# A change to a kernel

A Trainium2 kernel in raw Bass. Each change is traced through the code before it is run; then its result is given, and at the end why.

## The inputs

From the reference program:

~~~python
D_MODEL = 1024
BATCH = 1
SEQ = 512
DEPTH = 1
HEAD_DIM = 64
FOX_HEADS = 8
NSA_HEADS = 8
NSA_KV_HEADS = 2
CMP_BLOCK = 32
CMP_STRIDE = 16
CMP_HIDDEN = 256
SLC_BLOCK = 64
SLC_TOPK = 16
WINDOW = 512
Q_BLOCK = 128
N_GROUPS = 4
EXPERTS_PER_GROUP = 4
N_EXPERTS = N_GROUPS * EXPERTS_PER_GROUP
TOP_K_IN_GROUP = 2
D_EXPERT = 512
RMS_EPS = 1e-6
NEG_INF = -1e30
FORCE_SCORE = 1e4
FOX_W = FOX_HEADS * HEAD_DIM
NSA_W = NSA_HEADS * HEAD_DIM
NSA_KV_W = NSA_KV_HEADS * HEAD_DIM
IN_COLS = (FOX_W, FOX_W, FOX_W, FOX_HEADS,
           NSA_W, NSA_KV_W, NSA_KV_W, NSA_KV_W, NSA_KV_W, NSA_KV_W, NSA_KV_W, 3 * NSA_HEADS,
           D_MODEL, D_MODEL)
D_IN = sum(IN_COLS)
GRID_W = 64
EPS = 1e-6
NEG_INF_2 = -1e30
NA_HEADS = 8
NA_HEAD_DIM = 64
NA_WIN_H = 8
NA_WIN_W = 16
NA_QBLOCK_W = 16
NA_BAND_W = NA_QBLOCK_W + NA_WIN_W
NA_WIDTH = NA_HEADS * NA_HEAD_DIM
MLA_HEADS = 8
MLA_QK_NOPE = 64
MLA_QK_ROPE = 32
MLA_V_DIM = 64
MLA_Q_LORA = 256
MLA_KV_LORA = 128
MLA_QBLOCK = 128
def setup_inputs(seed=0):
    out = dict(first_inputs(seed))
    for name, value in second_inputs(seed + 1).items():
        if name != "x":
            out[name + "_2"] = value
    return out
def setup_inputs(seed=0):
    import zlib
    import numpy as np
    out = dict(_drawn_inputs(seed))
    spreads = {}
    factors = {'fox_q_g': 8.0,
     'fox_k_g': 4.316,
     'nsa_q_g': 8.0,
     'nsa_k_g': 7.517,
     'cmp_k_pos': 2.889,
     'b_group': 2.86,
     'b_router': 8.0,
     'mla_q_norm_g_2': 2.893,
     'ffn2_post_g_2': 3.368}
    for name, (base, spread) in spreads.items():
        noise = np.random.default_rng([zlib.crc32(name.encode()), seed]).standard_normal(out[name].shape)
        drawn = base * np.exp(spread * noise) if base else spread * noise
        out[name] = __import__('jax').numpy.asarray(drawn.astype(out[name].dtype))
    for name, factor in factors.items():
        out[name] = (out[name] * factor).astype(out[name].dtype)
    return out
~~~

## The kernel

This version passes the check below. Parts that the changes do not touch are left out, as marked.

~~~python
import numpy as np
P = 128
T, D = 512, 1024
NT = T // P
KD = D // P
H, DH = 8, 64
NE, NG, EPG, FE = 16, 4, 4, 512
NSLOT_BLOCKS = (2 * T + NE * (P - 1)) // P
F = 2816
NF = F // P
NCMP = 31
NEG = -1e30
STATIC = NE - 1
LAG = 2
# ... lines 15 to 68 left out
def weight_units(w):
# ... lines 70 to 84 left out
    for n, lo in enumerate((0, 512, 1024, 1544, 2056)):
# ... lines 86 to 90 left out
    for k, n in enumerate(("cmp_k_w1", "cmp_v_w1")):
# ... lines 92 to 114 left out
    for n, (lo, hi) in enumerate(((0, 512), (512, 1024), (1536, 1952), (1024, 1536))):
# ... lines 116 to 120 left out
    for k in range(2):
        for hf in range(2):
            unit([(0, 512, chunks(w["w_out_2"][0], 4 * k, 4 * k + 4, 512 * hf, 512 * hf + 512))],
                 "o2_psum", 8 * k + 4 * hf + 4)
# ... lines 125 to 128 left out
UNITS = HALF + (HALF + 1) // 2
AT_MID = AT_FFN1 + 2 * UNITS
AT_FFN2 = AT_MID + 14
# ... lines 132 to 139 left out
    plan, at = [], 0
    for d in range(4 * NT + 12 * NT):
        n = 2 if d < 4 * NT or (d - 4 * NT) % 12 < 8 else 4
        plan.append(items[at:at + n])
        at += n
    assert at == len(items)
    return plan
FILL = fill_plan()
MLA_AT = 4 * NT
# ... lines 149 to 159 stand in the diff
    from concourse import mybir
    f32, i32, f32r = mybir.dt.float32, mybir.dt.int32, mybir.dt.float32r
    ALU, ACT, AX = mybir.AluOpType, mybir.ActivationFunctionType, mybir.AxisListType
    ds = bass.ds
    def sb(name, shape, dt=f32):
        return nc.alloc_sbuf_tensor(name, shape, dt)
# ... lines 166 to 169 left out
    rstd = sb("rstd", [P, 32])
# ... lines 171 to 177 left out
    X_AT, H_AT, G_AT, RAW_AT, HT_AT, A_AT = 0, 4096, 8192, 10240, 22528, 30720
    LO_AT, HI_AT, AR = RAW_AT + 4096, RAW_AT + 8192, 17808
    areas = []
    for name, at, end in (("xarea", X_AT, H_AT), ("harea", H_AT, G_AT), ("garea", G_AT, RAW_AT), ("warea", RAW_AT, HT_AT),
                          ("tarea", HT_AT, A_AT), ("arena", A_AT, A_AT + AR)):
# ... lines 183 to 205 left out
    xres, hn, gain = whole(X_AT, NT, D), whole(H_AT, NT, D), whole(G_AT + D, D)
# ... lines 207 to 212 left out
        at, width = CONSTS[name]
# ... lines 214 to 223 left out
    zk, sq = hn[:, 0:2, :].rearrange("p a b -> p (a b)").rearrange("p (t n) -> p t n", t=NT), \
        hn[:, 2:4, :].rearrange("p a b -> p (a b)").rearrange("p (t n) -> p t n", t=NT)
# ... lines 226 to 239 left out
    gain_col = {k: small[:, 561 + 8 * n:569 + 8 * n] for n, k in enumerate((0, 2, 3, 4))}
    late = {k: small[:, 546 + 4 * (n % 3):550 + 4 * (n % 3)] for n, k in enumerate((0, 2, 3, 4))}
# ... lines 242 to 254 left out
        at, width = LISTS[name]
# ... lines 256 to 273 left out
    mla_block = {(kind, p): of_pair[p][k] for p in range(4) for k, kind in enumerate(("qn", "qr", "kn"))}
# ... lines 275 to 281 left out
    o2_part = carve(4096, NT, D)
    psum = nc.alloc_psum_tensor("psum", [P, 8, 512], f32)
    ps = [psum[:, i, :] for i in range(8)]
# ... lines 285 to 287 left out
    names = """rows_in0 rows_in1 rows_in2 rows_in3 early0 early1 early2 early3 ident_in const_in col_in0 cols_late moe0 moe1 moe2 moe3 moe4 moe5 moe6 moe7 moe8 moe9 moe10 moe11
# ... lines 289 to 291 left out
        raw0 raw1 split_hi split_lo unit_done
# ... lines 293 to 295 left out
        tab_psum fox_tab na_tab mla_tab score_psum scored expd recd scaled scaled_dve pt_psum pt_ready pv_psum o_high o_evac o_sq
# ... lines 297 to 299 left out
        ff_silu gated hid_high ff_hid fd_psum f_evac
        z2_psum z2_evac rpb_moved xrev_in band_in cn_ready cn_psum ct_ready ct_low
        mla_psum mla_act mla_dve sq_added late_ready nrm_psum o2_psum o2_first out_dma""".split()
# ... lines 303 to 306 left out
    def moe_unit(b, i):
# ... lines 308 to 314 left out
        elif i >= 6:
# ... lines 316 to 341 left out
    def split_high(u, i=0):
        act = nc.scalar
        sem, value = unit_in(u)
        act.wait_ge(sem, value + (i * 16))
        if u >= 2:
            unit_through(act, u - 2, i)
        act.activation(w_hi[:, u % 2, :], raw_of(u), ACT.Copy).then_inc(s["split_hi"], 1)
    def split_low(u, i=0):
        dve = nc.vector
        dve.wait_ge(s["split_hi"], i + (u + 1))
        dve.tensor_tensor(w_lo[:, u % 2, :], raw_of(u), w_hi[:, u % 2, :].bitcast(f32), ALU.subtract)\
            .then_inc(s["split_lo"], 1)
# ... lines 354 to 363 left out
        for dims, at, from_dims, from_at in pieces:
            ins = act.activation(view(w_hi[:, u % 2, :], dims, at), view(raw_of(u), from_dims, from_at), ACT.Copy)
        ins.then_inc(s["split_hi"], 1)
    def latent_low(u, pieces):
        dve = nc.vector
        dve.wait_ge(s["split_hi"], u + 1)
        for dims, at, from_dims, from_at in pieces:
            ins = dve.tensor_tensor(view(w_lo[:, u % 2, :], dims, at), view(raw_of(u), from_dims, from_at),
                                    view(w_hi[:, u % 2, :].bitcast(f32), dims, at), ALU.subtract)
        ins.then_inc(s["split_lo"], 1)
# ... lines 374 to 381 left out
    def make_phase(name):
        units, steps, groups = [], [], []
# ... lines 384 to 387 left out
        for pair in range(len(heads) // 2):
            kind = heads[2 * pair][0]
            both = [heads[2 * pair + e_][1] for e_ in range(2)]
            for h in both:
                groups.append(dict(kind=kind, h=h, first=len(steps) // 2))
            branches = {"fox": ("fox",), "nsa": ("slc", "win", "cmp"), "na": ("na",), "mla": ("mla",)}[kind]
            for br in branches:
# ... lines 395 to 398 left out
                for i in range(NT):
                    for e_, h in enumerate(both):
# ... lines 401 to 413 left out
                        elif br == "cmp":
# ... lines 415 to 417 left out
                        elif kind == "na":
# ... lines 419 to 427 left out
                        steps.append(st)
                if br == "cmp":
                    for e_, h in enumerate(both):
                        pv.append((e_, vcmp[:, 64 * (h // 4):64 * (h // 4) + 64], (0, 0, T), (0, T), False, True))
                elif kind == "na":
                    for b in range(4):
                        for j in range(2):
                            for e_, h in enumerate(both):
                                pv.append((e_, Vband[:, b, 512 * j + 64 * h:512 * j + 64 * h + 64], (j + 2 * (pair % 2), P * b, P * b + P),
                                           (P * b, P * b + P), j == 0, j == 1))
                else:
                    for j in range(NT):
                        for e_, h in enumerate(both):
# ... lines 441 to 446 left out
            for h in range(2):
                groups[-1 - h]["end"] = len(steps)
        return dict(name=name, units=units, steps=steps, groups=groups,
                    tab={"first": [tab[:, k, :] for k in range(4)], "second": tab2}[name], n_pairs=len(heads) // 2)
    phases = [make_phase("first"), make_phase("second")]
    n_steps = n_units = n_pairs = 0
    for ph in phases:
        ph.update(n0=n_steps, u0=n_units, p0=n_pairs)
        n_steps += len(ph["steps"])
        n_units += len(ph["units"])
        n_pairs += ph["n_pairs"]
    alone = len(phases[0]["steps"])
# ... lines 459 to 464 left out
        return table[:, st["shift"]:st["shift"] + st["keys"]]
    def tables_at(ph, d):
        if ph["name"] == "second":
            yield from TABLE_ROUND.get(d, ())
            return
        for g, group in enumerate(ph["groups"]):
# ... lines 471 to 478 stand in the diff
        return [(0, n)] if n <= 256 else [(0, n // 2), (n // 2, n)]
    def attend_pe(pe, ph, table=None, fill=None):
        steps, units, n0, u0 = ph["steps"], ph["units"], ph["n0"], ph["u0"]
        rounds = len(steps) // 2
        if table and ph["name"] == "first":
            table(0)
            table(1)
        for d in range(rounds + LAG):
# ... lines 487 to 489 left out
            for m in range(2 * (d - LAG), 2 * (d - LAG) + 2):
                if 0 <= m:
                    st = steps[m]
                    if n0 + m >= 2:
                        pe.wait_ge(s["pt_ready"], n0 + m - 1)
                    pe.wait_ge(*scaled(n0 + m))
                    bank, pbuf = ps[2 + st["e"]], st["pb"][:, (n0 + m) % 4, :]
                    for j, (c0, rows) in enumerate(st["blocks"]):
                        mm = nc.tensor.transpose(bank[0:rows, P * j:P * j + P], pbuf[:, c0:c0 + rows], ident)
                    mm.then_inc(s["pt_psum"], 1)
            if d < rounds:
                two = steps[2 * d:2 * d + 2]
                if n0 + 2 * d >= 2:
                    pe.wait_ge(s["scored"], n0 + 2 * d)
# ... lines 504 to 519 left out
                            mm = nc.tensor.matmul(ps[st["e"]][:, a:b], st["rot"][0], st["rot"][1][:, a:b], start=False, stop=True)
                            if b == n:
                                mm.then_inc(s["score_psum"], 1)
                if mask:
                    for st in two:
                        nc.tensor.matmul(ps[st["e"]][:, n - P:n], mask_r[:, 0, :], mask_r[:, 1, :], start=False, stop=True)\
# ... lines 526 to 535 stand in the diff
                    pe.wait_ge(*mla_evac(MLA_JOBS.index(("v", NT - 1))))
                if unit["opens"] and pair >= 2:
                    pe.wait_ge(s["o_evac"], pair - 1)
                bank = ps[4 + pair % 2]
                for e_, lhsT, (j, a, b), (c, d_), start, stop in unit["pv"]:
                    mm = nc.tensor.matmul(half(bank, e_)[:, c:d_], lhsT, PT[0:lhsT.shape[0], e_, j, a:b], start=start, stop=stop)
                mm.then_inc(s["pv_psum"], 1)
    def attend_dve(dve, ph, evac, table=None, fill=None, opening=None):
        steps, n0 = ph["steps"], ph["n0"]
        rounds = len(steps) // 2
# ... lines 546 to 554 left out
        for d in range(rounds + LAG):
# ... lines 556 to 560 left out
            for m in range(2 * d, 2 * d + 2):
                if m < len(steps):
                    st = steps[m]
# ... lines 564 to 571 left out
                    nc.vector.tensor_tensor_reduce(
                        out=st["pb"][:, (n0 + m) % 4, 0:n], in0=ps[st["e"]][:, 0:n], in1=bias_of(ph, st), scale=st["scale"],
                        scalar=3e38, op0=ALU.add, op1=ALU.min, accum_out=nmax[:, k:k + 1]).then_inc(s["scored"], 1)
                if n0 >= alone and m % 2 == 0 and 0 <= m - 1 < len(steps):
                    recip(m - 1)
                    k = (n0 + m - 1) % 8
                    p = steps[m - 1]["pb"][:, (n0 + m - 1) % 4, 0:steps[m - 1]["keys"]]
                    dve.wait_ge(s["recd"], n0 + m)
                    nc.vector.tensor_scalar(p, p, rr[:, k:k + 1], None, ALU.mult).then_inc(s["scaled_dve"], 1)
                if 0 <= m - 1 < len(steps) and (n0 < alone or m % 2):
# ... lines 582 to 585 left out
            if fill:
                fill(d)
    def attend_act(act, ph, evac, table=None, fill=None, split=None):
        steps, n0, u0 = ph["steps"], ph["n0"], ph["u0"]
        rounds = len(steps) // 2
# ... lines 591 to 593 left out
        for d in range(rounds + LAG):
# ... lines 595 to 597 left out
            if fill:
                fill(d)
            for m in range(2 * (d - LAG), 2 * (d - LAG) + 2):
                if 0 <= m:
                    st = steps[m]
                    u = u0 + st["u"]
                    act.wait_ge(s["pt_psum"], n0 + m + 1)
                    if st["first"] and u >= 1:
                        act.wait_ge(s["pv_psum"], u - 1 if ph["name"] == "second" and 1 <= st["u"] < 4 else u)
                    nj, rows = len(st["blocks"]), st["rows"]
                    src = ps[2 + st["e"]][0:rows, 0:P * nj].rearrange("p (j q) -> p j q", j=nj)
                    nc.scalar.activation(PT[0:rows, st["e"], st["j0"]:st["j0"] + nj, st["dst"]:st["dst"] + P], src, ACT.Copy)\
                        .then_inc(s["pt_ready"], 1)
            for m in range(2 * d, 2 * d + 2):
                if m < len(steps):
                    st = steps[m]
                    act.wait_ge(s["scored"], n0 + m + 1)
# ... lines 615 to 625 left out
    def attend_pool(pool, ph, between=None):
        steps, n0 = ph["steps"], ph["n0"]
        for m, st in enumerate(steps):
# ... lines 629 to 640 left out
    first, second = phases
# ... lines 642 to 644 left out
    def mla_jobs(d):
        return [j for j in (2 * (d - JOBS_AT), 2 * (d - JOBS_AT) + 1) if 0 <= j < len(MLA_JOBS)]
    def fill_unit(job):
        kind, j = job
        per, at = {"ga": (2, AT_MIX), "fu": (4, AT_MIX + 4), "gb": (2, AT_MIX + 6), "nu": (4, AT_MIX + 10)}[kind]
# ... lines 650 to 657 left out
    assert ENDS[("ga", 4)] > 4 * NT + LAG - 1
    def free_tab(eng, ph, g):
        if g >= 4:
            eng.wait_ge(s["scored"], ph["n0"] + ph["groups"][g - 4]["end"])
# ... lines 662 to 666 left out
    with block, nc.allow_non_contiguous_dma(reason="gains of heads and outputs, a column each"):
        @block.sync
        def _(sp):
# ... lines 670 to 672 left out
            def feed(u):
                if u >= EARLY + RAW:
                    sp.wait_ge(s["split_lo"], u - RAW + 1)
# ... lines 676 to 695 left out
            sp.wait_ge(s["pt_psum"], len(first["steps"]))
# ... lines 697 to 702 left out
            def expert_unit(b, i, e):
# ... lines 704 to 707 left out
                elif not isinstance(n, int):
# ... lines 709 to 722 left out
            for b in range(1, STATIC):
                for i in range(6):
                    n = moe_unit(b, i)[0]
                    if n in (4, 5):
                        sp.wait_ge(s["split_lo"], AT_OUT + n - 1)
                    if n == 6:
                        for t in range(NT):
                            sp.wait_ge(s["hn_ready"], t + 1)
                            sp.dma_start(Xn[t * P:(t + 1) * P, :], hn[:, t, :]).then_inc(s["xn_out"], 16)
# ... lines 732 to 753 left out
            def ffn_half(g, name, at, behind=None):
                gu, first_chunk, u0 = w[name + "_w_gu_2"][0], HALF * g, at + UNITS * g
                def gate_up_unit(v, i):
                    u = u0 + v
                    sp.wait_ge(s["split_lo"], i + (u - RAW + 1))
# ... lines 759 to 778 left out
            for u in range(AT_MID, AT_FFN2):
                feed(u)
                if u == AT_MID + 9:
                    for r in range(4):
                        if r % 2 == 0:
                            sp.wait_ge(s["z2_evac"], 6 + r)
                        for b, band in enumerate((0, 8, 24, 32)):
# ... lines 786 to 797 left out
        def _(pool):
# ... lines 799 to 810 left out
            def premultiplied(n):
                pool.wait_ge(s["gain_in"], 16 * (n + 1))
                pool.wait_ge(s["sumsq"], 4 * (1 + 2 * n) + 1)
                nc.gpsimd.tensor_tensor(hn[:, 0, :], hn[:, 0, :], gain, ALU.mult).then_inc(s["premul_pool"], 1)
# ... lines 815 to 817 left out
            for k, name in enumerate(("fox_q_g", "fox_k_g", "nsa_q_g", "nsa_k_g")):
                for a in (0, 64):
                    pool.dma_start(gcol[a:a + 64, k:k + 1], w[name].rearrange("a d -> d a")).then_inc(s["head_gain_in"], 16)
            for k, name in enumerate(("cmp_k_pos", "cmp_v_pos")):
# ... lines 822 to 826 left out
            for k, name in enumerate(("cmp_k_w2", "cmp_v_w2")):
# ... lines 828 to 832 left out
            for k, name in enumerate(("na_out_norm_g_2", "mla_out_norm_g_2")):
# ... lines 834 to 838 left out
            for g, last in enumerate((4, 8, 16, 24)):
# ... lines 840 to 912 left out
                pool.wait_ge(s["o_sq"], pairs)
                nc.gpsimd.tensor_tensor(sq_sum[k], sq_sum[k], sq_new[k], ALU.add).then_inc(s["sq_added"], 1)
            def between(m):
                if m == 24:
                    pool.wait_ge(s["tab_psum"], 2 * H)
                    nc.gpsimd.memset(zero_tab, 0.0).then_inc(s["mla_tab"], 1)
# ... lines 919 to 925 stand in the diff
            load_gain(3)
            premultiplied(3)
        @block.tensor
        def _(pe):
            def keep_busy(bank, n, cols=512):
                for _ in range(n):
# ... lines 932 to 944 left out
            def to_features(k, ready=None):
                for t in range(NT):
                    pe.wait_ge(s["hn_ready"], t + 1)
                    for half_ in range(2):
                        for c in range(4):
                            mm = nc.tensor.transpose(ps[2 * t + half_][:, P * c:P * c + P],
                                                     hn[:, t, P * (4 * half_ + c):P * (4 * half_ + c) + P], ident)
# ... lines 952 to 954 left out
            def project(n, cols):
                for h in range(2):
                    u = 2 * n + h
                    pe.wait_ge(s["split_lo"], u + 1)
# ... lines 959 to 980 left out
            def heads_to_features(src, free):
                for p_, (sem, value) in enumerate(free):
# ... lines 983 to 998 left out
            def compressed(kv, h):
                u = AT_COMPRESS + 2 * kv + h
                pe.wait_ge(s["split_lo"], u + 1)
# ... lines 1002 to 1052 left out
            def fill_chunk(job, c):
# ... lines 1054 to 1057 left out
                if c == 0:
                    pe.wait_ge(s["split_lo"], u + 1)
                    if kind == "ga" and j == 0:
                        pe.wait_ge(s["fox_tab"], 2)
                    elif kind == "ga" and 1 <= j <= 4:
                        pe.wait_ge(s["gate_scaled"], j)
                    elif kind == "ga" and j == 5:
                        pe.wait_ge(s["fox_tab"], H)
                    elif kind == "ga" and j >= 6:
                        pe.wait_ge(s["gate_scaled"], j - 1)
                    elif kind == "fu":
                        pe.wait_ge(s["o_evac"], 4)
                        pe.wait_ge(*((s["gate_scaled"], 7 + j) if j < 2 else (s["mixed"], j - 1)))
                    elif kind == "gb":
                        pe.wait_ge(*((s["mixed"], 7 + j) if j < 2 else (s["gate_scaled"], 8 + j - 1)))
                    elif kind == "nu":
                        pe.wait_ge(s["o_evac"], 8)
# ... lines 1075 to 1080 left out
            def fill(m):
                for job, c in FILL[m]:
                    fill_chunk(job, c)
                if m == 0:
                    compressed_features(1)
                    pe.wait_ge(s["kcn_ready"], 1)
                    for g in range(2):
                        mm = nc.tensor.transpose(ps[5][:, 64 * g:64 * g + NCMP], kcn[:, P * g:P * g + P],
                                                 ident[0:NCMP, 0:NCMP])
                    mm.then_inc(s["kcn_psum"], 1)
                if m == 1:
                    compressed_rows(1)
                    pe.wait_ge(s["kct_ready"], 1)
                    pe.wait_ge(s["vcmp_ready"], 1)
            attend_pe(pe, first, fox_table, fill)
# ... lines 1096 to 1098 left out
            pe.wait_ge(s["pt_ready"], len(first["steps"]))
            for k in range(4):
                u = AT_OUT + k
                pe.wait_ge(s["split_lo"], u + 1)
                for m in range(8):
                    t, hf = divmod(m, 2)
# ... lines 1105 to 1108 left out
                    for c in (2 * k, 2 * k + 1):
                        mm = products(ps[m], hT_hi[:, c, P * t:P * t + P], hT_lo[:, c, P * t:P * t + P],
                                      *weights(u, 1024 * (c % 2) + 512 * hf, 512), c == 0, c == KD - 1)
# ... lines 1112 to 1170 left out
            def down(b, first_unit):
# ... lines 1172 to 1174 left out
                for i in range(2):
                    n = moe_unit(b + 1, first_unit + i)[0]
                    for c in (2 * i, 2 * i + 1):
                        pe.wait_ge(s["moe_lo"], 2 * n + (c % 2 + 1))
                        for hf in range(2):
                            at = 1024 * (c % 2) + 512 * hf
                            mm = products(ps[4 + hf], HT_hi[:, c, :], HT_lo[:, c, :], w_hi[:, i % 2, at:at + 512],
# ... lines 1182 to 1200 left out
            def ffn_half(g):
# ... lines 1202 to 1204 left out
                def gate_up_unit(v, i=0):
                    u = u0 + v
                    pe.wait_ge(s["split_lo"], i + (u + 1))
                    if v >= 2:
                        pe.wait_ge(s["ff_hid"], i + (base + v - 1))
                    elif g % 2:
                        pe.wait_ge(s["f_evac"], evac - 8 + 2 * v + 2)
# ... lines 1212 to 1226 left out
                for j in range(0, HALF, 2):
                    u = u0 + HALF + j // 2
                    n = min(2, HALF - j)
                    pe.wait_ge(s["split_lo"], u + 1)
                    if j == 0 and g % 2:
                        pe.wait_ge(s["f_evac"], evac)
                    elif j == 0:
# ... lines 1234 to 1238 left out
                    for m in (4, 5, 6, 7, 0, 1, 2, 3) if j == 0 else range(8):
                        t, hf = divmod(m, 2)
                        if j == 0 and m == 0:
                            pe.wait_ge(s["ff_hid"], base + HALF)
                        for c in range(j, j + n):
                            col = 512 * (n * hf + c - j)
# ... lines 1245 to 1254 left out
            pe.wait_ge(s["f_evac"], 16)
# ... lines 1256 to 1259 left out
            for n in range(2):
                for h in range(2):
                    u = AT_MID + 2 * n + h
                    pe.wait_ge(s["split_lo"], u + 1)
# ... lines 1264 to 1286 left out
            def latent(r, h):
                u = AT_MID + 4 + h
                if r == 0:
                    pe.wait_ge(s["split_lo"], u + 1)
# ... lines 1291 to 1298 left out
                elif r == NT - 1:
                    mm.then_inc(s["unit_done"], 1)
            def values(r, h):
                u = AT_MID + 6 + h
                if r == 0:
                    pe.wait_ge(s["split_lo"], u + 1)
# ... lines 1305 to 1312 left out
                elif r == NT - 1:
# ... lines 1314 to 1324 left out
            def mla_job(j):
                kind, p = MLA_JOBS[j]
                bank, q_u, kv_u = ps[6 + j % 2], AT_MID + 8, AT_MID + 9
# ... lines 1328 to 1332 left out
                pe.wait_ge(s["split_lo"], (q_u if kind in ("qn", "qr") else kv_u) + 1)
# ... lines 1334 to 1337 left out
                elif kind == "kn":
# ... lines 1339 to 1343 left out
            def norm_sums(k):
                pe.wait_ge(s["sq_added"], 2 * k + 2)
                pe.wait_ge(s["o_sq"], 4 * k + 4)
                for t in range(NT):
                    for i, a in enumerate((sq_sum[k], sq_new[k])):
# ... lines 1349 to 1351 left out
            def out_product(bank, k, hf, t, cs):
                u, (high, low) = AT_MID + 10 + 2 * k + hf, o2[k]
                for c in cs:
                    mm = products(bank, high[:, c, P * t:P * t + P], low[:, c, P * t:P * t + P],
                                  *weights(u, 512 * c, 512), c == 0, c == 3)
                return mm
            def out_job(i):
                hf, t = divmod(i, NT)
                if t == 0:
                    pe.wait_ge(s["split_lo"], AT_MID + 10 + hf + 1)
                if i == 0:
                    pe.wait_ge(s["o_evac"], 12)
                if i == 1:
                    pe.wait_ge(s["late_ready"], 1)
                if i >= 2:
                    pe.wait_ge(s["o2_first"], i - 1)
                out_product(ps[6 + i % 2], 0, hf, t, range(4)).then_inc(s["o2_psum"], 1)
            def second_fill(d):
# ... lines 1370 to 1376 left out
                elif d < 8:
# ... lines 1378 to 1380 left out
                    pe.wait_ge(s["z2_first"], 8)
                    na_table(3)
                if d == 8:
                    pe.wait_ge(s["z2_evac"], 8)
                    for g in (6, 7):
                        na_table(g)
# ... lines 1387 to 1417 stand in the diff
            ffn_half(2)
            ffn_half(3)
        @block.scalar
        def _(act):
            steps_done, roots = counter(), counter()
            def chained(ins):
# ... lines 1424 to 1438 left out
            def squares(k, tiles):
                for t in tiles:
                    if k:
                        act.wait_ge(s["res_ready"], 4 * (k - 1) + t + 1)
                    nc.scalar.activation(hn[:, t, :], xres[:, t, :], ACT.Square, accum_out=ss[:, t:t + 1])\
                        .then_inc(s["sumsq"], 1)
            def norm_squares(k):
                warm()
                squares(k, range(NT))
                root(rstd[:, 0:NT])
# ... lines 1449 to 1468 left out
            def post_squares(evacuated):
                warm()
                for t in range(NT):
                    act.wait_ge(s["f_evac"], evacuated(t))
                    nc.scalar.activation(arena[:, t * D:t * D + D], hn[:, t, :], ACT.Square, accum_out=ss[:, t:t + 1])\
                        .then_inc(s["sumsq"], 1)
                root(rstd[:, 0:NT])
            split_high(0)
            raw_high(0)
            split_high(1)
# ... lines 1479 to 1485 left out
            def z_copy(n, dst, cols):
                split_high(2 * n + 2)
# ... lines 1488 to 1496 left out
                split_high(2 * n + 3)
# ... lines 1498 to 1500 left out
            root(rstd[:, 0:32])
            z_copy(1, zs[1], 512)
            root(rstd[:, 0:32])
            z_copy(2, vf, 512)
            z_copy(3, zs[2], 512)
            root(rstd[:, 0:32])
# ... lines 1507 to 1512 left out
            root(rstd[:, 0:16])
# ... lines 1514 to 1518 left out
            for kv in range(2):
                split_high(AT_COMPRESS + 2 + kv)
# ... lines 1521 to 1523 left out
                else:
                    split_high(AT_MIX)
                act.wait_ge(s["cmp_psum"], kv + 1)
                nc.scalar.activation(hid[:, kv, :], ps[kv][0:62, 0:256], ACT.Gelu_apprx_tanh).then_inc(s["gelu_done"], 1)
            root(rstd[0:NCMP, 0:2])
            split_high(AT_MIX + 1)
# ... lines 1530 to 1534 left out
            def pair_high(ph, dst, gains_=None):
                def evac(u):
# ... lines 1537 to 1541 left out
                    by_band = ph is second and pair < 4
# ... lines 1543 to 1545 left out
                    if ph is second:
# ... lines 1547 to 1556 left out
            def fill(m):
                for job, end in ENDS.items():
                    kind, j = job
                    if end == m - 1 and kind in ("ga", "gb"):
                        t_ = (tan_a if kind == "ga" else tan_b)[j]
                        act.wait_ge(s["gate_scaled"], j + 1 + (0 if kind == "ga" else 8))
                        nc.scalar.activation(t_, t_, ACT.Tanh, scale=0.5)\
                            .then_inc(s["tan_done"], 1)
            def split(m):
                for u in split_at.get(m, []):
                    split_high(u)
            attend_act(act, first, pair_high(first, lambda pair: oT[pair // 4][0][:, pair % 4, :]), fox_table, fill, split)
            for j in range(8):
                act.wait_ge(s["mix_sum"], j + 1)
                nc.scalar.activation(hT_hi[:, j, :], mixtmp[:, j % 2, :], ACT.Copy).then_inc(s["mix_high"], 1)
                if j in (3, 7):
                    split_high(AT_OUT + j // 4)
            for k in range(2, 4):
                split_high(AT_OUT + k)
# ... lines 1576 to 1623 left out
            split_high(AT_FFN1)
            split_high(AT_FFN1 + 1)
            late_features(2)
            def ffn_half(g):
                base = HALF * g
                u0 = (AT_FFN1, AT_FFN1 + UNITS, AT_FFN2, AT_FFN2 + UNITS)[g]
                def chunk(v, i=0):
# ... lines 1631 to 1635 left out
                    split_high(u0 + v + 2, i)
# ... lines 1637 to 1643 left out
                for v in range(HALF + 2, UNITS):
                    split_high(u0 + v)
                if g < 3:
                    split_high(u0 + UNITS)
                if g % 2 == 0:
                    for m in range(8):
                        t, hf = divmod(m, 2)
                        act.wait_ge(s["fd_psum"], 8 * g + m + 1)
                        nc.scalar.activation(hn[:, t, 512 * hf:512 * hf + 512], ps[m], ACT.Identity,
                                             scale=late[(2, 4)[g // 2]][:, t:t + 1]).then_inc(s["f_evac"], 1)
                    split_high(u0 + UNITS + 1)
# ... lines 1655 to 1657 left out
            split_high(AT_MID + 1)
            late_features(3)
            for n in range(2):
                split_high(AT_MID + 2 * n + 2)
                if n == 0:
                    row_copy(3, ps[7])
                split_high(AT_MID + 2 * n + 3)
            def second_opening(d):
                for r in {3: (0, 1), 4: (2, 3)}.get(d, ()):
# ... lines 1667 to 1669 left out
                for n, r in {7: ((0, 0), (1, 2)), 8: ((2, 1), (3, 3))}.get(d, ()):
# ... lines 1671 to 1673 left out
                for c in {9: (0, 1), 10: (2, 3)}.get(d, ()):
# ... lines 1675 to 1682 left out
            def second_closing(d):
                if d in (2, 4):
                    split_high(AT_MID + 5 + d // 2)
                if d == 5:
                    root(rstd[:, 16:24])
                if d == 6:
# ... lines 1689 to 1698 stand in the diff
            split_high(AT_FFN2)
            post_squares(lambda t: 16 + 4 + t + 1)
            split_high(AT_FFN2 + 1)
            late_features(4)
            ffn_half(2)
            ffn_half(3)
            post_squares(lambda t: 32 + 2 * t + 2)
        @block.vector
        def _(dve):
# ... lines 1708 to 1719 left out
            def row_rstd():
                norms[0] += 1
                dve.wait_ge(s["sumsq"], 4 * norms[0])
                variance(rstd[:, 0:NT], ss[:, 0:NT], D).then_inc(s["var_ready"], 1)
                inverse_root(rstd[:, 0:NT])
            def norm_rows():
                row_rstd()
                dve.wait_ge(s["gain_in"], 16)
                for t in range(NT):
                    V.scalar_tensor_tensor(out=hn[:, t, :], in0=xres[:, t, :], scalar=rstd[:, t:t + 1], in1=gain,
# ... lines 1730 to 1746 left out
            def premultiply(t):
                dve.wait_ge(s["gain_in"], 16 * (gains_used[0] + 1))
                dve.wait_ge(s["sumsq"], 4 * norms[0] + t + 1)
                V.tensor_tensor(hn[:, t, :], hn[:, t, :], gain, ALU.mult).then_inc(s["premul"], 1)
            def post_norm(factor, done=()):
# ... lines 1752 to 1756 left out
                V.tensor_scalar(rstd[:, 0:NT], ss[:, 0:NT], f2 / D, f2 * 1e-6, ALU.mult, ALU.add).then_inc(s["var_ready"], 1)
                premultiply(NT - 1)
                inverse_root(rstd[:, 0:NT])
                n = gains_used[0]
                for t in range(NT):
                    dve.wait_ge(*((s["premul"], 3 * (n - 1) + t) if t else (s["premul_pool"], n)))
                    V.scalar_tensor_tensor(out=xres[:, t, :], in0=hn[:, t, :], scalar=rstd[:, t:t + 1], in1=xres[:, t, :],
# ... lines 1764 to 1773 left out
            split_low(0)
            raw_low(0)
            split_low(1)
            late_root(0)
            split_low(2)
# ... lines 1779 to 1783 left out
            def head_norm(g):
# ... lines 1785 to 1791 left out
                variance(rstd[:, 0:n], ss[:, 0:n], DH).then_inc(s["var_ready"], 1)
                inverse_root(rstd[:, 0:n])
                if g < 3:
                    z = zs[g].rearrange("p t (h d) -> p (t h) d", d=DH)
                    V.tensor_tensor(z, z, rstd[:, 0:32].unsqueeze(2).to_broadcast([P, 32, DH]), ALU.mult)\
                        .then_inc(s["head_ready"], 1)
                else:
                    out_ = zk.rearrange("p t (s two d) -> p t s two d", two=2, d=DH)
                    r = rstd[:, 0:16].rearrange("p (t s) -> p t s", t=NT)
# ... lines 1801 to 1813 left out
            split_low(3)
            chained(V.tensor_scalar(gcol[64:128, 2:3], gcol[64:128, 2:3], 2.0, None, ALU.mult))
            head_norm(0)
            split_low(4)
            split_low(5)
            head_copy(0)
            head_norm(1)
            split_low(6)
            split_low(7)
            head_copy(1)
            split_low(8)
            split_low(9)
            head_norm(2)
            split_low(10)
            head_copy(2)
            split_low(11)
# ... lines 1830 to 1844 left out
            split_low(12)
# ... lines 1846 to 1851 left out
            split_low(13)
# ... lines 1853 to 1860 left out
            split_low(AT_COMPRESS + 2)
# ... lines 1862 to 1867 left out
            split_low(AT_COMPRESS + 3)
# ... lines 1869 to 1874 left out
            split_low(AT_MIX)
# ... lines 1876 to 1879 left out
            variance(rstd[0:NCMP, 0:2], ss[0:NCMP, 0:2], DH).then_inc(s["var_ready"], 1)
            inverse_root(rstd[0:NCMP, 0:2])
            for two in range(2):
                ins = V.tensor_tensor(kcn.rearrange("p (g two d) -> p g two d", g=2, two=2)[:, :, two, :],
                                      kcs.rearrange("p (g d) -> p g d", g=2),
                                      rstd[0:NCMP, 0:2].unsqueeze(2).to_broadcast([NCMP, 2, DH]), ALU.mult)
            ins.then_inc(s["kcn_ready"], 1)
            split_low(AT_MIX + 1)
# ... lines 1888 to 1896 left out
            def pair_low(ph, dst, gains_=None):
                def evac(u):
                    unit = ph["units"][u]
                    pair = unit["pair"]
                    high, low = (a.bitcast(f32) if i == 0 else a for i, a in enumerate(dst(pair)))
                    i = ps[4 + (ph["p0"] + pair) % 2]
                    dve.wait_ge(s["o_high"], ph["p0"] + pair + 1)
                    by_band = ph is second and pair < 4
# ... lines 1905 to 1909 left out
                    elif by_band:
# ... lines 1911 to 1916 left out
                    ins.then_inc(s["o_evac"], 1)
                return evac
            def fill(m):
                compressed_rest(m)
                for (kind, j), end in ENDS.items():
                    if end == m - 1 and kind == "fu":
                        dve.wait_ge(s["fill_psum"], 8 + j + 1)
                        dve.wait_ge(s["tan_done"], j + 1)
                        V.scalar_tensor_tensor(out=tan_a[j], in0=tan_a[j], scalar=1.0, in1=ps[fill_bank((kind, j))],
                                               op0=ALU.add, op1=ALU.mult).then_inc(s["mixed"], 1)
                for u in split_at.get(m, []):
                    split_low(u)
# ... lines 1929 to 1991 left out
            for k, oh in enumerate((oh1, oh2)):
# ... lines 1993 to 2091 left out
            split_low(AT_FFN1)
            split_low(AT_FFN1 + 1)
# ... lines 2094 to 2104 left out
            def ffn_half(g):
                base = HALF * g
                u0 = (AT_FFN1, AT_FFN1 + UNITS, AT_FFN2, AT_FFN2 + UNITS)[g]
                def chunk(v, i=0):
# ... lines 2109 to 2118 left out
                    split_low(u0 + v + 2, i)
# ... lines 2120 to 2124 left out
                for v in range(HALF + 2, UNITS):
                    split_low(u0 + v)
                if g % 2 == 0:
                    split_low(u0 + UNITS)
                    split_low(u0 + UNITS + 1)
                else:
                    for m in range(8):
                        t, hf = divmod(m, 2)
                        part = hn[:, t, 512 * hf:512 * hf + 512]
                        dve.wait_ge(s["fd_psum"], 8 * g + m + 1)
                        V.scalar_tensor_tensor(out=part, in0=ps[m], scalar=late[(2, 4)[g // 2]][:, t:t + 1], in1=part,
                                               op0=ALU.mult, op1=ALU.add).then_inc(s["f_evac"], 1)
# ... lines 2137 to 2139 left out
            split_low(AT_MID)
            raw_low(3)
            split_low(AT_MID + 1)
            late_root(3)
            def na_table(g):
                dve.wait_ge(s["tab_psum"], H + g + 1)
                free_tab(dve, second, g)
                src = ps[TABLE_BANK[g]][:, 0:384].rearrange("p (j u) -> p j u", j=8)
                for v, off_ in enumerate((0, 8, 16)):
# ... lines 2149 to 2152 left out
            for n in range(2):
                split_low(AT_MID + 2 * n + 2)
# ... lines 2155 to 2169 left out
                if n == 0:
                    split_low(AT_MID + 3)
# ... lines 2172 to 2179 left out
            def second_opening(d):
                for c in {9: (0, 1), 10: (2,)}.get(d, ()):
                    dve.wait_ge(s["ct_ready"], c + 1)
                    V.tensor_tensor(cT_lo[:, c, :], ps[6 + c % 2], cT_hi[:, c, :].bitcast(f32), ALU.subtract).then_inc(s["ct_low"], 1)
                for j in mla_jobs(d - 1):
                    kind, p = MLA_JOBS[j]
                    if kind not in BY_ACT:
                        dve.wait_ge(s["mla_psum"], j + 1)
                        if kind == "qr":
                            dve.wait_ge(s["const_in"], 48)
                            ins = V.tensor_tensor(mla_block[kind, p], ps[6 + j % 2], rope_t, ALU.mult)
                        else:
                            ins = V.tensor_copy(vm[:, p, :], ps[6 + j % 2])
# ... lines 2193 to 2201 stand in the diff
                    hf, t = divmod(i, NT)
                    dve.wait_ge(s["o2_psum"], i + 1)
                    V.tensor_scalar(o2_part[:, t, 512 * hf:512 * hf + 512], ps[6 + i % 2], rstd[:, 24 + t:25 + t], None, ALU.mult)\
                        .then_inc(s["o2_first"], 1)
            def late_variance(k):
                dve.wait_ge(s["nrm_psum"], k + 1)
                roots_at = 24 + 4 * k
                variance(rstd[:, roots_at:roots_at + 4], ps[7][:, 4 * k:4 * k + 4], 512).then_inc(s["var_ready"], 1)
                V.memset(nmax[:, 0:1] if k else ss[:, 31:32], 0.0).then_inc(s["late_ready"], 1)
            def second_closing(d):
                for u in {0: (5,), 3: (6,), 5: (7,)}.get(d, ()):
                    split_low(AT_MID + u)
                for t in {3: (0, 1), 4: (2, 3)}.get(d, ()):
                    dve.wait_ge(s["z2_evac"], t + 1)
                    for k, (a, b_) in enumerate(((0, 256), (256, 384))):
# ... lines 2217 to 2219 left out
                if d == 4:
                    chained(variance(rstd[:, 16:20], ss[:, 16:20], 256))
                    variance(rstd[:, 20:24], ss[:, 20:24], 128).then_inc(s["var_ready"], 1)
                    cos3, sin3 = (c_(n).rearrange("p (t f) -> p t f", t=NT) for n in ("cos", "sin"))
                    rope(z3[:, :, 384:400], z3[:, :, 400:416], cos3, sin3)
                if d == 6:
                    inverse_root(rstd[:, 16:24])
                for t in {6: (0, 1), 7: (2, 3)}.get(d, ()):
                    for k, (a, b_) in enumerate(((0, 256), (256, 384))):
                        ins = V.scalar_tensor_tensor(out=z3[:, t, a:b_], in0=z3[:, t, a:b_],
                                                     scalar=rstd[:, 16 + 4 * k + t:17 + 4 * k + t],
                                                     in1=small[:, 600 + a:600 + b_], op0=ALU.mult, op1=ALU.mult)
                    ins.then_inc(s["cn_ready"], 1)
                if d == 7:
# ... lines 2234 to 2246 stand in the diff
                for t in range(NT):
                    if hf and t == 2:
# ... lines 2249 to 2255 stand in the diff
            premultiply(2)
            post_norm(1.0, (1, 2))
            raw_low(4)
            split_low(AT_FFN2 + 1)
            late_root(4)
            ffn_half(2)
# ... lines 2262 to 2286 left out
~~~

## The check

Each version is built for the chip and then run in the instruction-level simulator with its race detector on. The run must end, and the outputs must be finite and agree with the reference within bounds. A version can fail by a data race, a semaphore race, a deadlock, NaN or inf, wrong values, a read of memory that it has not written, or a refusal by the build. The simulator fills memory that was never written with NaN and refuses most reads of bytes that still belong to an earlier tile.

## Change 1, to the kernel above

~~~diff
--- before.py
+++ after.py
@@ -149,11 +149,12 @@
 TABLE_ROUND = {1: (3,), 5: (4, 5), 9: (6, 7)}
 TABLE_BANK = (0, 1, 2, 7, 7, 5, 4, 5)
 LATENT_BANK, VALUE_BANK = (6, 4, 5, 7), (6, 5, 4, 7)
-JOBS_AT, PV_LATE = 10, 9
+JOBS_AT, PV_LATE = 11, {10: (0,), 11: (1,)}
+OUT_BANK = ((6, 0, 1, 2), (3, 4, 5, 6))
 MLA_JOBS = ([("qn", 0), ("qr", 0), ("kn", 0)] + [("v", t) for t in range(NT)]
             + [(kind, p) for p in range(1, 4) for kind in ("qn", "qr", "kn")])
 BY_ACT = ("qn", "kn")
-OUT_ROUND = {d: i for i, d in enumerate((20, 21, 23, 24, 26, 27, 29, 30))}
+OUT_ROUND = {d: i for i, d in enumerate((21, 22, 24, 25, 27, 28, 30, 31))}
 ENDS = {x[0]: m for m, items in enumerate(FILL) for x in items}
 def build_blocks(nc, w, out):
     import concourse.bass as bass
@@ -471,8 +472,8 @@
             if g >= 2 and d == ph["groups"][g - 2]["first"] + g % 2:
                 yield g
     def unit_ends(ph, d):
-        if ph["name"] == "second" and d <= PV_LATE:
-            return (0, 1) if d == PV_LATE else ()
+        if ph["name"] == "second" and d <= max(PV_LATE):
+            return PV_LATE.get(d, ())
         st = ph["steps"][2 * (d - LAG)] if 0 <= d - LAG < len(ph["steps"]) // 2 else None
         return (st["u"],) if st and st["last"] else ()
     def pieces_of(n):
@@ -526,10 +527,12 @@
                             .then_inc(s["score_psum"], 1)
                 if fill:
                     fill(d)
+            elif fill and ph["name"] == "second":
+                fill(d)
             for u in unit_ends(ph, d):
                 unit = units[u]
                 pair = ph["p0"] + unit["pair"]
-                pe.wait_ge(s["pt_ready"], n0 + 2 * (d - LAG) + 2)
+                pe.wait_ge(s["pt_ready"], n0 + 2 * NT * (u + 1))
                 if ph["name"] == "second" and u == 0:
                     pe.wait_ge(s["band_in"], 16 * 16)
                 if ph["name"] == "second" and u == 4:
@@ -919,7 +922,7 @@
                 if m == 40:
                     pool.wait_ge(s["pt_psum"], second["n0"] + 2 * MLA_AT)
                     load_gain(2)
-                if m in (22, 30, 54, 62):
+                if m in (26, 30, 54, 62):
                     add_squares(m // 32, 2 + 4 * (m // 32) + (m % 32 == 30))
             attend_pool(pool, second, between)
             premultiplied(2)
@@ -1387,31 +1390,37 @@
                 if d in (8, 9):
                     latent_turned(2 * (d - 8))
                     latent_turned(2 * (d - 8) + 1)
-                if d == PV_LATE:
+                if d in PV_LATE:
                     pe.wait_ge(s["na_tab"], H)
                 for j in mla_jobs(d):
                     mla_job(j)
-                if d == 18:
+                if d == 19:
                     pe.wait_ge(*mla_evac(len(MLA_JOBS) - 1))
                     pe.wait_ge(*mla_evac(len(MLA_JOBS) - 2))
                     norm_sums(0)
                 if d in OUT_ROUND:
                     out_job(OUT_ROUND[d])
+                if d == 2 * MLA_AT:
+                    pe.wait_ge(s["split_lo"], AT_MID + 12 + 1)
+                    pe.wait_ge(s["o2_first"], 7)
+                    pe.wait_ge(s["o_evac"], 15)
+                    out_product(ps[OUT_BANK[0][0]], 1, 0, 0, range(3))
+                if d == 2 * MLA_AT + 1:
+                    pe.wait_ge(s["scored"], second["n0"] + len(second["steps"]))
+                    for t in (1, 2):
+                        out_product(ps[OUT_BANK[0][t]], 1, 0, t, range(3))
             attend_pe(pe, second, fill=second_fill)
-            pe.wait_ge(s["pt_ready"], second["n0"] + len(second["steps"]))
-            pe.wait_ge(s["split_lo"], AT_MID + 12 + 1)
-            for t in range(NT):
-                out_product(ps[t], 1, 0, t, range(3))
-            pe.wait_ge(s["o_evac"], 16)
+            out_product(ps[OUT_BANK[0][3]], 1, 0, 3, range(3))
             pe.wait_ge(s["o2_first"], 8)
             norm_sums(1)
+            pe.wait_ge(s["o_evac"], 16)
             for t in range(NT):
-                out_product(ps[t], 1, 0, t, (3,)).then_inc(s["o2_psum"], 1)
+                out_product(ps[OUT_BANK[0][t]], 1, 0, t, (3,)).then_inc(s["o2_psum"], 1)
             pe.wait_ge(s["split_lo"], AT_MID + 13 + 1)
             for t in range(NT):
                 if t == NT - 1:
-                    pe.wait_ge(s["late_ready"], 2)
-                out_product(ps[4 + t], 1, 1, t, range(4)).then_inc(s["o2_psum"], 1)
+                    pe.wait_ge(s["f_evac"], 17)
+                out_product(ps[OUT_BANK[1][t]], 1, 1, t, range(4)).then_inc(s["o2_psum"], 1)
             pe.wait_ge(s["f_evac"], 24)
             keep_busy(ps[7], 3)
             raw_features(4, lambda t: pe.wait_ge(s["res_ready"], 12 + t + 1))
@@ -1689,10 +1698,10 @@
                     latent_high(AT_MID + 8, Q_PARTS)
                 if d == 8:
                     latent_high(AT_MID + 9, KV_PARTS)
-                if d == 19:
+                if d == 20:
                     root(rstd[:, 24:28])
-                if d in (18, 20, 25, 31):
-                    split_high(AT_MID + {18: 10, 20: 11, 25: 12, 31: 13}[d])
+                if d in (19, 21, 26, 32):
+                    split_high(AT_MID + {19: 10, 21: 11, 26: 12, 32: 13}[d])
             attend_act(act, second, pair_high(second, lambda pair: o2[pair // 4][0][:, pair % 4, :], 984),
                        fill=second_opening, split=second_closing)
             root(rstd[:, 28:32])
@@ -2193,9 +2202,9 @@
                         ins.then_inc(s["mla_dve"], 1)
                 if d == MLA_AT:
                     dve.wait_ge(s["mla_tab"], 1)
-                if d == 19:
+                if d == 20:
                     late_variance(0)
-                if d == 20:
+                if d == 21:
                     inverse_root(rstd[:, 24:28])
                 if d - 1 in OUT_ROUND:
                     i = OUT_ROUND[d - 1]
@@ -2234,13 +2243,12 @@
                     V.tensor_copy(view(krot_rows, [[P, NT], [32, 4], [1, 32]]), view(z3[:, 0, 384:416], [[416, NT], [0, 4], [1, 32]]))\
                         .then_inc(s["cn_ready"], 1)
                     latent_low(AT_MID + 8, Q_PARTS)
-                if d == 9:
+                if d == 10:
                     latent_low(AT_MID + 9, KV_PARTS)
-                if d in (19, 21, 26):
-                    split_low(AT_MID + {19: 10, 21: 11, 26: 12}[d])
+                if d in (20, 22, 27, 33):
+                    split_low(AT_MID + {20: 10, 22: 11, 27: 12, 33: 13}[d])
             attend_dve(dve, second, pair_low(second, lambda pair: [a[:, pair % 4, :] for a in o2[pair // 4]], 984), na_table,
                        second_closing, second_opening)
-            split_low(AT_MID + 13)
             late_variance(1)
             inverse_root(rstd[:, 28:32])
             for hf in range(2):
@@ -2249,7 +2257,7 @@
                         premultiply(t - 1)
                     at = slice(512 * hf, 512 * hf + 512)
                     dve.wait_ge(s["o2_psum"], 8 + 4 * hf + t + 1)
-                    V.scalar_tensor_tensor(out=hn[:, t, at], in0=ps[4 * hf + t], scalar=rstd[:, 28 + t:29 + t], in1=o2_part[:, t, at],
+                    V.scalar_tensor_tensor(out=hn[:, t, at], in0=ps[OUT_BANK[hf][t]], scalar=rstd[:, 28 + t:29 + t], in1=o2_part[:, t, at],
                                            op0=ALU.mult, op1=ALU.add).then_inc(s["f_evac"], 1)
                 if hf == 0:
                     split_low(AT_FFN2)
~~~

### Trace

1. The hunks in order.
 - Constants: `JOBS_AT` 10→11. `PV_LATE` becomes {10:(0,), 11:(1,)}. New `OUT_BANK`. `OUT_ROUND` keys each move one later.
 - `unit_ends` reads the dict.
 - `attend_pe`: the second phase's `fill` also runs at d = 32, 33. The `pt_ready` target becomes `n0 + 2 * NT * (u + 1)`.
 - Pool: `add_squares` m 22→26.
 - `second_fill`: `na_tab` wait at 10 and 11, `norm_sums(0)` at 19, partial out products at 32 and 33. The tail is reordered onto banks 6,0,1,2 and 3,4,5,6, and `late_ready` 2 is replaced by `f_evac` 17.
 - ScalarE: root at 20, splits at 19, 21, 26, 32.
 - VectorE: variance 20, inverse root 21, `latent_low` of +9 at 10, `split_low` at 20, 22, 27, 33. The read bank is `OUT_BANK[hf][t]`.

2. Counts. Each unit has 2·NT = 8 steps. The first phase has 4 + 12 = 16 units and 128 steps, so n0 = 128, u0 = 16, p0 = 8. The second has 8 units, 64 steps and 32 rounds, so d runs 0 to 33 and `2 * MLA_AT` = 32. Unit u ends naturally at d = 4u+5: 5, 9, 13, 17, 21, 25, 29, 33. With the dict, unit 0 comes at 10, unit 1 at 11, unit 2 at 13. None is lost or doubled.

3. Does the new `pt_ready` target hold in both phases? At a natural end the old value is n0 + 2(4u+3) + 2 = n0 + 8u + 8, which is the new one. First phase u=15 gives 128. Second phase u=0 gives 136 and u=1 gives 144, the copies of exactly those units. Closed.

4. Can ScalarE overwrite PT before the late products, or block them? Its wait at a unit's first step is `u - 1 if ph["name"] == "second" and 1 <= st["u"] < 4 else u`. Unit 2 (m=16, copied at d=10) needs `pv_psum` ≥ 17, which is unit 0's product at PE d=10. Before that product PE d=10 needs `pt_ready` 144 at most (steps up to 15, copied at d=9), `scored` 148 (VectorE d=9) and `na_tab` 8 (`TABLE_ROUND` 9). None comes from behind ScalarE's wait. At PE d=11, m=18 needs step 16 copied, which follows unit 0's product. Unit 3 (m=24, d=12) needs 18, from PE d=11. Unit 2 reuses PT slots 0,1, unit 3 slots 2,3. No cycle and no early overwrite.

5. Banks 4 and 5 for units 0 and 1: tables 6 and 7 use banks 4 and 5, and both rounds hold `pe.wait_ge(s["na_tab"], H)` before the product. Pair 8 needs `o_evac` 7, pair 9 needs 8, pair 10 (d=13) needs 9. Pair 8's evacuation needs only PE d=10. These close.

6. Jobs 0 and 1 are now issued at PE d=11, ahead of unit 1's product in that round. Could their evacuation overwrite what that product reads? It reads PT and `Vband`. Units 2 and 3 read the same two buffers at d=13 and d=17, while jobs already ran from d=10 before the change. The carving lines are left out, but the printed order adds no new kind of reader beside these writers.

7. Job timing: 16 jobs over d = 11 to 18. Pair 0's blocks (jobs 0–2) are evacuated by 13 and used at 16. Pair 1's (7–9) are evacuated by 16, used at 20. Pair 2's (10–12) by 18, used at 24. Pair 3's (13–15) by 19, used at 28. `latent_low` for +9 at VectorE d=10 comes before job 2 (kn) at PE d=12. `norm_sums(0)` at 19 waits for the last two evacuations, which VectorE does in its opening of d=19.

8. Pool. `between(26)` waits `o_sq` ≥ 2 (argument 2+0+0), from pair 9's evacuation after PE d=11. Pool has then served steps through round 12, so PE d=11 lacks nothing. At the old 22 the wait would come in round 11; 26 is looser. Pair 2's square follows PE d=13, so the add in round 13 is available. m=30 waits 3 (product d=13). m=54 and 62 wait 6 and 7 (products d=25, 29). Does 26 pass a parity filter? It is even, like 22. No hang shown.

9. Weight slots. +10: ScalarE 19, after +8's last job at PE 18; VectorE 20; first use PE 21. +11: ScalarE 21, VectorE 22, use PE 27. +12 needs `o2_psum` 4 (PE 25), ScalarE 26, VectorE 27, use PE 32. +13 needs `o2_psum` 8 (PE 31), ScalarE 32, VectorE 33. Unit order on `split_lo` is kept. The printed `fill(d)` of `attend_dve` sits in the loop over `rounds + LAG`, so 33 is reached. ScalarE's `split` call is in lines left out; whether it runs at 32 is not visible.

10. Root chain: `norm_sums(0)` PE 19, variance VectorE 20, root ScalarE 20 (closing), inverse root VectorE 21, first scaled read VectorE 22. The order of roots is unchanged. `out_job(1)` on bank 7 at PE 22 waits `late_ready` 1.

11. PE d=32: `mla_jobs(32)` starts at 42, so empty. Bank 6 was last used by out_job 6 (PE 30), read at VectorE 31; `o2_first` 7 covers i=0..6. Chunks 0–2 are pairs 12–14; `o_evac` 15 covers them, pair 14 having its product at PE 29. `split_lo` +13 count covers +12's weights. out_job 7 is in bank 7, untouched.

12. PE d=33: banks 0 and 1 held scores, which VectorE reads; `scored` n0+64 covers every one, and no score matmul follows. Step 63 is scored in round 31, so the wait clears. Unit 7's product then waits `pt_ready` 192, so bank 2 and bank 3 transposes have been read before bank 2 is written by t=3's partial product.

13. Accumulation: each bank 6,0,1,2 gets `first_mm` at c=0 and c=3 later. The PSUM page of the Trainium skill says such a clear covers only the bank written, so intermixed groups in separate banks keep their sums. Between the parts only bank 5 (unit 7, pair 15), transposes in 2,3 (before bank 2's group opens) and bank 7 (`norm_sums(1)`) are written. Closed.

14. Tail. Bank 7: `o2_first` 8 before `norm_sums(1)`. That call waits `o_sq` 8 and `sq_added` 4, both free of later PE work. `o_evac` 16 precedes chunk 3. Then hf=1: bank 3 is free by `pt_ready` 192, bank 4 by `o_evac` 15, bank 5 by `o_evac` 16, and any ScalarE square of them by `o_sq` 8. Bank 6 holds hf 0, t 0 until VectorE reads it; the prior `f_evac` total is 16, so 17 is that read. VectorE needs only `nrm_psum`, the root and `o2_psum` 9: the two counts come from earlier on PE, and the root, ScalarE's, needs no later PE work.

15. Dropped `late_ready` 2 guarded bank 7, which hf=1 no longer writes. The next bank 7 writer is `keep_busy(ps[7], 3)`, behind `f_evac` 24; those writes use `rstd` 28–31, which descend from the variance read. VectorE reads `ps[OUT_BANK[hf][t]]`, the same table.

16. Weighing. No printed line shows a missing wait, a cycle, or a bank with two owners. The riskiest access is the last product into bank 6, closed by `pe.wait_ge(s["f_evac"], 17)`. Next is bank 0/1 at d=33, closed by the `scored` wait. The residue is ScalarE's unseen `split` at 32 and the unseen aliasing. A pass is expected.

Verdict before the run: it passes the check (chance of passing: 87 in 100).

### Result

The version passed the check.

## Why change 1 passed

A near version deadlocked:

~~~text
DeadlockException: Deadlock detected!
simulate(): machine quiescent with 18 timeline(s) still parked — deadlock:
  core 0 I-12460: parked on SemWait { wait: SyncWait { sync_type: semaphore, id: 197, ant_name: Some("pv_psum"), wait_mode: sem_ge_imm, wait_value: Some(17), wait_reg: None }, receive_overhead_ns: 8 }
  core 0 I-1462: parked on SemWait { wait: SyncWait { sync_type: semaphore, id: 192, ant_name: Some("recd"), wait_mode: sem_ge_imm, wait_value: Some(149), wait_reg: None }, receive_overhead_ns: 35 }
[cut]
~~~

From that version to this one:

~~~diff
--- before.py
+++ after.py
@@ -533,5 +533,5 @@
                 unit = units[u]
                 pair = ph["p0"] + unit["pair"]
-                pe.wait_ge(s["pt_ready"], n0 + 2 * (d - LAG) + 2)
+                pe.wait_ge(s["pt_ready"], n0 + 2 * NT * (u + 1))
                 if ph["name"] == "second" and u == 0:
                     pe.wait_ge(s["band_in"], 16 * 16)
~~~

The tightest place is the delayed product of unit 0, now in PE round d=10. PE must wait for this unit's transposes to be copied, but must not wait for unit 2's copies. ScalarE guards those: with u = 16 + 2, `u - 1 if ph["name"] == "second" and 1 <= st["u"] < 4 else u` asks for `pv_psum` ≥ 17 before it copies step 16. The first phase gives 16 increments, so the 17th is unit 0's own product.

The line that keeps it right is `pe.wait_ge(s["pt_ready"], n0 + 2 * NT * (u + 1))`: 128 + 8 = 136 for unit 0 and 144 for unit 1, copies that need no second-phase product.

The near version kept `n0 + 2 * (d - LAG) + 2`. At d=10 that is 146, which includes steps 16 and 17. PE waits for their copies while ScalarE waits for PE's product. The message shows this side: `pv_psum`, wait value 17. The wait on `recd` 149 is likely downstream; its line is not printed.

Before the change both units came at d=9, where the old formula gives 144, so no cycle arose. The rule comes from the code's wait arithmetic, and the message confirms it.

On a chip. No chip run of this version is shown, and a pass in the simulator leaves that open.

The trace in hindsight. The forecast was right. Step 4 decided it: PE d=10 needs "`pt_ready` 144 at most", while ScalarE's step 16 needs `pv_psum` 17. Step 3 supplies the targets 136 and 144, though it never evaluates the old formula at d=10, where it gives 146.

Step 4 is false in "Unit 3 (m=24, d=12)": m = 2·(d − LAG) puts that copy at d=14. The wait of 18 stays right and the conclusion holds.

Step 7 is false in saying that VectorE does both of the last two evacuations. Job 14 is ("qr", 3) and is VectorE's, but job 15 is ("kn", 3), and `BY_ACT = ("qn", "kn")` takes it away from VectorE; the lines that evacuate it on ScalarE are left out. The pass shows that both waits clear.

Step 6 rests on the left-out carving and step 9 on the left-out `split` call; step 8's place of `between` is also unprinted. The pass settles these for the simulator: no race, and the run ends.

To carry over. When a product is moved to a later round, recompute every wait target derived from the round number, and check that it does not include copies which themselves wait for that product.
